# A change to a kernel

A Trainium2 kernel in Tile for eight cores. Each change is traced through the code before it is run; then its result is given, and at the end why.

## The inputs

From the reference program:

~~~python
D_MODEL = 1024
BATCH = 1
SEQ = 1024
DEPTH = 1
CHUNK = 64
HEAD_DIM = 64
POOL_WINDOWS = (2, 4, 8, 16)
POOL_WIDTH = D_MODEL // 4
POOL_GROUP = POOL_WIDTH // len(POOL_WINDOWS)
DSA_WIDTH = 3 * D_MODEL // 8
DSA_HEADS = DSA_WIDTH // HEAD_DIM
FOX_WIDTH = 3 * D_MODEL // 8
FOX_HEADS = FOX_WIDTH // HEAD_DIM
MIX_WIDTH = POOL_WIDTH + DSA_WIDTH + FOX_WIDTH
IDX_HEADS = 8
IDX_DIM = 32
DSA_TOPK_MAX = 256
DSA_QBLOCK = 32
FOX_QBLOCK = 128
RMS_EPS = 1e-6
IN_SIZES = (
    POOL_WIDTH, POOL_WIDTH,
    DSA_WIDTH, DSA_WIDTH, DSA_WIDTH, DSA_WIDTH,
    IDX_HEADS * IDX_DIM, IDX_DIM, IDX_HEADS,
    FOX_WIDTH, FOX_WIDTH, FOX_WIDTH, FOX_WIDTH,
    FOX_HEADS,
)
IN_COLS = 2 * POOL_WIDTH + 4 * DSA_WIDTH + IDX_HEADS * IDX_DIM + IDX_DIM + IDX_HEADS + 4 * FOX_WIDTH + FOX_HEADS
kernel_name = 'hybrid_pool_dsa_fox_chunk_causal'
_drawn_inputs = setup_float32
def setup_float32(seed: int = 0) -> dict:
    key = jax.random.key(0)
    ks = jax.random.split(key, 9)
    x = jax.random.normal(ks[0], (BATCH, SEQ, D_MODEL), jnp.float32)
    w_in = jax.random.normal(ks[1], (DEPTH, D_MODEL, IN_COLS), jnp.float32) * D_MODEL ** -0.5
    norm_g = 1.0 + 0.02 * jax.random.normal(ks[2], (DEPTH, D_MODEL), jnp.float32)
    pool_w = jax.random.normal(ks[3], (DEPTH, len(POOL_WINDOWS), POOL_GROUP, POOL_GROUP), jnp.float32) * POOL_GROUP ** -0.5
    pool_scale = 1.0 + 0.1 * jax.random.normal(ks[4], (DEPTH, POOL_WIDTH), jnp.float32)
    fox_bf = 3.0 + 0.5 * jax.random.normal(ks[5], (DEPTH, FOX_HEADS), jnp.float32)
    w_out = jax.random.normal(ks[6], (DEPTH, MIX_WIDTH, D_MODEL), jnp.float32) * MIX_WIDTH ** -0.5
    final_g = 1.0 + 0.02 * jax.random.normal(ks[7], (D_MODEL,), jnp.float32)
    return {'x': x, 'w_in': w_in, 'norm_g': norm_g, 'pool_w': pool_w, 'pool_scale': pool_scale,
            'fox_bf': fox_bf, 'w_out': w_out, 'final_g': final_g}
def setup_float32(seed=0):
    import zlib
    import numpy as np
    out = dict(_drawn_inputs(seed))
    spreads = {}
    factors = {'norm_g': 5.933, 'fox_bf': 4.402, 'final_g': 2.861}
    for name, (base, spread) in spreads.items():
        noise = np.random.default_rng([zlib.crc32(name.encode()), seed]).standard_normal(out[name].shape)
        drawn = base * np.exp(spread * noise) if base else spread * noise
        out[name] = __import__('jax').numpy.asarray(drawn.astype(out[name].dtype))
    for name, factor in factors.items():
        out[name] = (out[name] * factor).astype(out[name].dtype)
    return out
def setup_inputs():
    return {k: jnp.asarray(v).astype(jnp.bfloat16) for k, v in setup_float32(0).items()}
~~~

## The kernel

This version passes the check below.

~~~python
import contextlib
import numpy as np
from concourse import mybir
import concourse.bass as bass
F32 = mybir.dt.float32
F16 = mybir.dt.float16
BF = mybir.dt.bfloat16
ALU = mybir.AluOpType
ACT = mybir.ActivationFunctionType
GROUPS = [list(range(8))]
NITER = 9
NEG = -30000.0
def input_shard_spec():
    return {}
def _consts():
    p = np.arange(128)
    g, i = p // 16, p % 16
    lim = np.zeros((8, 128, 8), np.float32)
    pool = np.zeros((8, 128, 8, 128), np.float16)
    for c in range(8):
        pos = 128 * g + 16 * c + i
        n = (pos // 64 + 1) * 64
        n2 = 128 * (g + 1)
        lim[c, :, 0] = pos
        lim[c, :, 1] = n
        lim[c, :, 2] = 1024.0 / n2
        nn = np.maximum(n, 257).astype(np.float64)
        hi = np.sqrt(np.maximum(n2 - 256, 0) / 256.0) + 0.02
        lo = -np.sqrt(np.maximum(n2 / (nn - 255) - 1, 0)) - 0.02
        lo = np.where(n > 256, lo, -1.0)
        hi = np.where(n > 256, hi, 1.0)
        lim[c, :, 3] = 1 - 1024.0 / n2
        lim[c, :, 4] = -np.log(hi - lo)
        lim[c, :, 5] = -1024.0 / n2
        lim[c, :, 6] = -lo / (hi - lo)
        lim[c, :, 7] = np.where(n > 256, 3e38, -1e29)
        hpos = 128 * g + 16 * ((c + 7) % 8) + i
        for wi, wd in enumerate((2, 4, 8, 16)):
            cnt = np.minimum(pos + 1, wd).astype(np.float64)
            for s in range(2):
                src = pos if s == 0 else hpos
                d = pos[None, :] - src[:, None]
                m = ((d >= 0) & (d < wd) & (src[:, None] >= 0)) / cnt[None, :]
                if s == 1:
                    m = m * (src[:, None] // 16 == pos[None, :] // 16 - 1)
                else:
                    m = m * (src[:, None] // 16 == pos[None, :] // 16) - np.eye(128)
                pool[c, :, s * 4 + wi, :] = m
    cst = np.zeros((128, 408), np.float32)
    q2 = np.arange(128)
    cst[:, 0:128] = np.eye(128)
    cst[:, 128:256] = (q2[:, None] % 16 == (np.arange(128) // 8)[None, :])
    cst[:, 256:384] = (q2[:, None] <= q2[None, :])
    cst[:, 384:392] = (q2[:, None] // 16 == np.arange(8)[None, :])
    cst[:, 392:408] = (q2[:, None] // 8 == np.arange(16)[None, :])
    return lim, pool, cst
def kernel(tc, ins, outs):
    nc = tc.nc
    x, w_in, norm_g, pool_w = ins["x"], ins["w_in"], ins["norm_g"], ins["pool_w"]
    pool_scale, fox_bf, w_out, final_g = ins["pool_scale"], ins["fox_bf"], ins["w_out"], ins["final_g"]
    out = outs[0]
    lim_t, pool_t, cst_t = _consts()
    lim_d = nc.inline_tensor(lim_t, name="limtab")
    pool_d = nc.inline_tensor(pool_t, name="pooltab")
    one_d = nc.inline_tensor(np.ones((1, 6144), np.float16), name="onetab")
    cst_d = nc.inline_tensor(cst_t.astype(mybir.dt.np(BF)), name="csttab")
    pid = nc.sync.partition_id()
    wv = w_in[0].rearrange("(k p) c -> p k c", p=128)
    ENG = mybir.EngineType
    with contextlib.ExitStack() as es:
        sb = es.enter_context(tc.sbuf_pool(name="sb", bufs=1))
        wk = es.enter_context(tc.sbuf_pool(name="wk", bufs=2))
        ps = es.enter_context(tc.psum_pool(name="ps", bufs=2))
        es.enter_context(tc.manual_schedule())
        def T(shape, dt, name, tag=None):
            if tag:
                return sb.tile(shape, dt, name=name, tag=tag)
            return sb.tile(shape, dt, name=name)
        def big():
            return ps.tile([128, 1024], F32, name="big", tag="big", bufs=3)
        def small(shape=(128, 512), dt=F32):
            return ps.tile(list(shape), dt, name="small", tag="small", bufs=2)
        mm = nc.tensor.matmul
        dma = nc.sync.dma_start
        def later(inst, after):
            tc.add_manual_dep(inst.ins, after.ins.name, mybir.DependencyInfo(mybir.DependencyClass.Sync, mybir.DependencyReason.DATA), reason="later")
        def bcast(dst, src, **kw):
            with tc.collective(replica_groups=GROUPS, shared_outs=[dst], sems=1) as cc:
                o = kw.pop("view", dst)
                cc.remote_dma_broadcast_einops(o, src, remote_sem=cc.sems[0], **kw)
                cc.wait_inc(cc.sems[0], 16, acquire=[dst])
        ROWS = dict(repeat="R (g i) f -> S (R i) g f", sizes=dict(i=16))
        cst = T([128, 408], BF, "cst")
        nc.scalar.dma_start(out=cst[:], in_=cst_d[:, :])
        g8 = T([8, 128], BF, "g8")
        nc.scalar.dma_start(out=g8[:], in_=norm_g[0].rearrange("(k p) -> k p", k=8))
        nc.scalar.preload_act_table_set("natural_log_exp_and_others")
        xo = T([128, 1024], BF, "xo")
        dma(out=xo[:], in_=x[0].rearrange("(g c i) d -> c g i d", g=8, c=8)[bass.ds(pid, 1), :, :, :].rearrange("o g i d -> (o g) i d"))
        widx = T([128, 8, 296], BF, "widx", tag="s_e")
        dma(out=widx[:], in_=wv[:, :, 2048:2344])
        lim = T([128, 8], F32, "lim")
        dma(out=lim[:], in_=lim_d[bass.ds(pid, 1), :, :].rearrange("o p t -> (o p) t"))
        bfB = T([128, 6], BF, "bfB")
        dma(out=bfB[:], in_=fox_bf[0:1, :].broadcast_to([128, 6]))
        wff = T([128, 8, 6], BF, "wff")
        dma(out=wff[:], in_=wv[:, :, 3880:3886])
        wk_ = [T([128, 8, 384], BF, "wk%d" % a, tag="t_wk%d" % a) for a in range(2)]
        wv_ = [T([128, 8, 384], BF, "wv%d" % a, tag="t_wv%d" % a) for a in range(2)]
        wq_ = [T([128, 8, 384], BF, "wq%d" % a, tag="t_wq%d" % a) for a in range(2)]
        wg_ = [T([128, 8, 384], BF, "wg%d" % a) for a in range(2)]
        Qa = [T([67, 6, 128], F16, "QaF"), T([65, 6, 128], F16, "QaD")]
        Kg = [T([67, 128, 6, 8], F16, "KgF", tag="t_kg"), T([65, 128, 6, 8], F16, "KgD")]
        Vg = [T([128, 8, 390], F16, "VgF"), T([128, 8, 390], F16, "VgD")]
        dma(out=wk_[0][:], in_=wv[:, :, 2728:3112])
        dma(out=wq_[0][:], in_=wv[:, :, 2344:2728])
        dma(out=wv_[0][:], in_=wv[:, :, 3112:3496])
        def const(v, name):
            t = T([128, 1], F32, name)
            nc.vector.memset(t[:], v)
            return t
        eps, tiny, forty, one1 = const(1e-6, "eps"), const(1e-20, "tiny"), const(40.0, "forty"), const(1.0, "one1")
        th = const(0.5, "th")
        L = T([128, 1152], F16, "L")
        nc.gpsimd.memset(L[:].bitcast(F32), 0.0)
        key = T([128, 1024], F32, "key", tag="s_c")
        nc.gpsimd.iota(key[:], pattern=[[1, 1024]], base=0, channel_multiplier=0, allow_small_or_imprecise_dtypes=True)
        key8 = T([128, 8], F32, "key8")
        nc.gpsimd.tensor_copy(key8[:], key[:, 0:8])
        idb = cst[:, 0:128]
        idn = T([128, 128], F16, "idn")
        nc.gpsimd.tensor_copy(idn[:], idb)
        id32 = T([128, 128], F32, "id32")
        nc.gpsimd.tensor_copy(id32[:], idb)
        on32 = T([128, 128], F32, "on32")
        nc.gpsimd.memset(on32[:], 1.0)
        sel = T([128, 24], F32, "sel")
        nc.gpsimd.tensor_copy(sel[:], cst[:, 384:408])
        wrm = T([128, 512], F16, "wrm")
        nc.vector.memset(wrm[:], 0.0)
        psc_ = ps.tile([128, 1024], F32, name="score", tag="big", bufs=3)
        def warm(n):
            for _ in range(n):
                mm(psc_[:, 0:512], wrm[:, 0:128], wrm[:], start=True, stop=True)
        warm(8)
        gT = T([128, 8], F32, "gT")
        pg = small([128, 8], BF)
        nc.tensor.transpose(pg[:], g8[:], cst[0:8, 0:8])
        nc.vector.tensor_copy(gT[:], pg[:])
        px = small([128, 8, 128], BF)
        for k in range(8):
            nc.tensor.transpose(px[:, k, :], xo[:, 128 * k:128 * k + 128], idb)
        xg = T([128, 8, 128], F32, "xg", tag="s_f")
        hb = T([128, 8, 128], BF, "hb")
        lb = T([128, 8, 128], BF, "lb")
        HV = [slice(0, 4), slice(4, 8)]
        for s in HV:
            nc.vector.tensor_tensor(out=xg[:, s, :], in0=px[:, s, :], in1=gT[:, s, None].broadcast_to([128, 4, 128]), op=ALU.mult)
        for s in HV:
            nc.scalar.copy(hb[:, s, :], xg[:, s, :])
            nc.vector.tensor_tensor(out=lb[:, s, :], in0=xg[:, s, :], in1=hb[:, s, :], op=ALU.subtract)
        junkA = T([128, 1024], BF, "junkA")
        def rstd(xt, name):
            ss = T([128, 1], F32, "ss" + name)
            nc.scalar.activation(out=junkA[:], in_=xt, func=ACT.Square, accum_out=ss[:])
            nc.scalar.activation(out=ss[:], in_=ss[:], func=ACT.Ln, scale=1.0 / 1024, bias=eps[:])
            r = T([128, 1], F32, "r" + name)
            nc.scalar.activation(out=r[:], in_=ss[:], func=ACT.Exp, scale=-0.5)
            return r
        ro = rstd(xo[:], "o")
        dg = T([128, 128], F32, "dg")
        nc.gpsimd.tensor_scalar(out=dg[:], in0=id32[:], scalar1=ro[:], scalar2=None, op0=ALU.mult)
        addm = T([128, 1024], F32, "addm")
        nc.vector.tensor_scalar(out=addm[:], in0=key[:], scalar1=lim[:, 1:2], scalar2=-1e30, op0=ALU.is_ge, op1=ALU.mult)
        nc.vector.scalar_tensor_tensor(out=addm[:], in0=key[:], scalar=-1e-6, in1=addm[:], op0=ALU.mult, op1=ALU.add)
        def proj_T(w3, pt=None, ts=range(3)):
            pt = pt or small()
            for t in ts:
                for k in range(8):
                    mm(pt[:, 128 * t:128 * t + 128], w3[:, k, 128 * t:128 * t + 128], hT[:, k, :], start=(k == 0), stop=(k == 7))
            return pt
        def kproj(a, pt=None):
            kT = T([64, 16, 6, 8], F16, "kT%d" % a)
            pt = pt or proj_T(wk_[a])
            v = pt[:, 0:384].rearrange("p (t g i) -> p t g i", t=3, i=16)
            d = kT[:].rearrange("p i (t two) g -> p two t g i", two=2)
            nc.scalar.copy(d[:, 0], v[0:64])
            op = nc.scalar.copy(d[:, 1], v[64:128])
            bcast(Kg[a][0:64], kT[:].rearrange("p i h g -> p (i h g)"), view=Kg[a][0:64].rearrange("p (r i) h g -> p r (i h g)", r=8), repeat="R p f -> S p R f")
            return op
        def vproj(a):
            vo = vos[a]
            pv = small()
            for k in range(8):
                mm(pv[:, 0:384], hT[:, k, :], wv_[a][:, k, :], start=(k == 0), stop=(k == 7))
            op = nc.scalar.copy(vo[:, :, 0:64], pv[:, 0:384].rearrange("p (h d) -> p h d", d=64))
            bcast(Vg[a][:], vo[:].rearrange("p h d -> p (h d)"), **ROWS)
            return op
        def qproj(a):
            pt = proj_T(wq_[a])
            v = pt[:, 0:384].rearrange("p (t q) -> p t q", q=128)
            d = Qa[a][0:64].rearrange("p (t two) q -> p two t q", two=2)
            nc.scalar.activation(out=d[:, 0], in_=v[0:64], func=ACT.Copy, scale=0.125)
            return nc.scalar.activation(out=d[:, 1], in_=v[64:128], func=ACT.Copy, scale=0.125)
        pi = small()
        for k in range(8):
            mm(pi[:, 0:296], hb[:, k, :], widx[:, k, :], start=(k == 0), stop=False)
        for k in range(4):
            mm(pi[:, 0:296], lb[:, k, :], widx[:, k, :], start=False, stop=False)
        prb = small()
        mm(prb[:, 0:128], on32[:], dg[:], start=True, stop=True)
        for k in range(4, 8):
            mm(pi[:, 0:296], lb[:, k, :], widx[:, k, :], start=False, stop=(k == 7))
        warm(4)
        rB = T([128, 128], F32, "rB")
        nc.scalar.copy(rB[:], prb[:, 0:128])
        hT = T([128, 8, 128], F16, "hT")
        for s in HV:
            nc.vector.tensor_tensor(out=hT[:, s, :], in0=xg[:, s, :], in1=rB[:, None, :].broadcast_to([128, 4, 128]), op=ALU.mult)
        zi = T([128, 296], F32, "zi")
        nc.scalar.activation(out=zi[:, 256:296], in_=pi[:, 256:296], func=ACT.Copy, scale=ro[:])
        nc.scalar.activation(out=zi[:, 0:256], in_=pi[:, 0:256], func=ACT.Copy, scale=ro[:])
        k3 = T([128, 96], F16, "k3")
        nc.vector.tensor_copy(k3[:, 0:32], zi[:, 256:288])
        nc.vector.tensor_copy(k3[:, 64:96], zi[:, 256:288])
        nc.vector.tensor_tensor(out=k3[:, 32:64], in0=zi[:, 256:288], in1=k3[:, 0:32], op=ALU.subtract)
        pk = small([96, 128], F16)
        nc.tensor.transpose(pk[:], k3[:], idn[:])
        ptk = proj_T(wk_[0], ts=[0, 1])
        k3T = T([96, 128], F16, "k3T")
        k3op = nc.vector.tensor_copy(k3T[:], pk[:])
        ikg = T([96, 8, 128], F16, "ikg")
        bcast(ikg[:], k3T[:], repeat="R p f -> S p R f")
        iqv = zi[:, 0:256].rearrange("p (h d) -> p h d", h=8)
        q3 = T([128, 8, 96], F16, "q3")
        nc.scalar.copy(q3[:, :, 32:64], iqv)
        nc.vector.tensor_copy(q3[:, :, 0:32], iqv)
        nc.vector.tensor_tensor(out=q3[:, :, 64:96], in0=iqv, in1=q3[:, :, 0:32], op=ALU.subtract)
        A = T([128, 16, 8], F32, "A")
        nc.gpsimd.tensor_tensor(
            out=A[:], in0=cst[:, 128:256].rearrange("p (q h) -> p q h", h=8),
            in1=zi[:, None, 288:296].broadcast_to([128, 16, 8]), op=ALU.mult)
        vos = [T([128, 6, 65], F16, "vo%d" % a) for a in range(2)]
        nc.gpsimd.memset(Qa[0][64:67], -1.0)
        for a in range(2):
            nc.gpsimd.memset(Qa[a][64:65].bitcast(F32), 0.0)
            nc.gpsimd.memset(vos[a][:, :, 64:65], 1.0)
        on16 = T([128, 128], F16, "on16")
        nc.gpsimd.memset(on16[:], 1.0)
        PTs = [T([128, 8, 128], F16, "PT%d" % j) for j in range(3)]
        for t in PTs:
            nc.gpsimd.memset(t[:, 4:8, 0:64], 0.0)
        pq2 = big()
        pq = small([96, 8, 128], F16)
        for h in range(8):
            nc.tensor.transpose(pq[:, h, :], q3[:, h, :], idn[:])
        proj_T(wk_[0], ptk, ts=[2])
        pl = pq2
        mm(pl[:, 0:8], A[:].rearrange("p q h -> p (q h)"), sel[:, 0:8], start=True, stop=True)
        iqT = T([96, 128, 8], F16, "iqT", tag="t_iqT")
        nc.scalar.copy(iqT[:, 64:128, :].rearrange("p q h -> p h q"), pq[:, :, 64:128])
        nc.vector.tensor_copy(iqT[:, 0:64, :].rearrange("p q h -> p h q"), pq[:, :, 0:64])
        iwc = T([128, 8], F32, "iwc")
        nc.vector.tensor_copy(iwc[:], pl[:, 0:8])
        nc.vector.tensor_tensor(
            out=L[:].rearrange("p (g c) -> p g c", c=144)[:, :, 0:16],
            in0=sel[:, None, 8:24].broadcast_to([128, 8, 16]), in1=iwc[:, :, None].broadcast_to([128, 8, 16]), op=ALU.mult)
        later(dma(out=wk_[1][:], in_=wv[:, :, 896:1280]), k3op)
        k0op = kproj(0, ptk)
        pff = small()
        for k in range(8):
            mm(pff[:, 0:6], hT[:, k, :], wff[:, k, :], start=(k == 0), stop=(k == 7))
        warm(3)
        u = T([128, 6], F32, "u")
        nc.vector.tensor_tensor(out=u[:], in0=pff[:, 0:6], in1=bfB[:], op=ALU.add)
        ua = T([128, 6], F32, "ua")
        nc.scalar.activation(out=ua[:], in_=u[:], func=ACT.Abs)
        nc.scalar.activation(out=ua[:], in_=ua[:], func=ACT.Exp, scale=-1.0)
        nc.scalar.activation(out=ua[:], in_=ua[:], func=ACT.Ln, bias=one1[:])
        lf = T([128, 6], F32, "lf")
        lfop = nc.vector.scalar_tensor_tensor(out=lf[:], in0=u[:], scalar=0.0, in1=ua[:], op0=ALU.min, op1=ALU.subtract)
        lc = T([128, 2, 8, 6], F32, "lc")
        lfg = lc[:, 0]
        nc.gpsimd.memset(lc[:, 1, 0, :], 0.0)
        bcast(lfg, lf[:], **ROWS)
        def forget_rows():
            for g in range(1, 8):
                nc.gpsimd.tensor_tensor(out=lc[:, 1, g, :], in0=lc[:, 1, g - 1, :], in1=lc[:, 0, g - 1, :], op=ALU.add)
            l16 = T([128, 2, 2, 48], F16, "l16")
            lcv = lc[:].rearrange("p a g h -> p a (g h)")
            nc.gpsimd.tensor_copy(l16[:, 0], lcv)
            nc.gpsimd.tensor_tensor(out=l16[:, 1], in0=lcv, in1=l16[:, 0], op=ALU.subtract)
            pf = small()
            for j in range(4):
                mm(pf[:, 0:48], (cst[:, 256:384], on16[:])[j // 2], l16[:, j % 2, j // 2, :], start=(j == 0), stop=(j == 3))
            Fc = T([128, 48], F32, "Fc")
            F16t = T([128, 2, 48], F16, "F16t")
            nc.scalar.copy(Fc[:].rearrange("p (h g) -> p h g", h=6), pf[:, 0:48].rearrange("p (g h) -> p h g", h=6))
            op = nc.scalar.copy(F16t[:, 0, :], Fc[:])
            nc.gpsimd.tensor_tensor(out=F16t[:, 1, :], in0=Fc[:], in1=F16t[:, 0, :], op=ALU.subtract)
            for a in range(2):
                dma(out=Kg[0][65 + a:66 + a].rearrange("o m h g -> o m (h g)"), in_=F16t[:, a, :])
            return op
        maskC = T([128, 1024], F16, "maskC")
        def dots(g):
            n = 128 * (g + 1)
            pd = big()
            for h0 in range(0, n, 512):
                m = min(512, n - h0)
                rhs = ikg[:].rearrange("p r (g i) -> p g r i", i=16)[:, h0 // 128:(h0 + m) // 128]
                mm(pd[:, h0:h0 + m], iqT[:, 16 * g:16 * g + 16, :].rearrange("p q h -> p (q h)"), rhs, start=True, stop=True)
            R = wk.tile([128, 1024], F16, name="R", tag="R", bufs=3)
            if g % 2 == 1:
                nc.scalar.activation(out=R[:, 0:n], in_=pd[:, 0:n], func=ACT.Relu)
            else:
                nc.vector.tensor_scalar(out=R[:, 0:n], in0=pd[:, 0:n], scalar1=0.0, scalar2=None, op0=ALU.max)
            return R
        def score(g, R):
            n = 128 * (g + 1)
            for h0 in range(0, n, 512):
                m = min(512, n - h0)
                mm(psc_[:, h0:h0 + m], L[:, 128 * g:128 * g + 128], R[:, h0:h0 + m], start=(g == 7), stop=(g == (0 if h0 == 0 else 4)))
        Rs = {7: dots(7), 6: dots(6)}
        mop = nc.vector.tensor_scalar(out=maskC[:], in0=key[:], scalar1=lim[:, 0:1], scalar2=NEG, op0=ALU.is_gt, op1=ALU.mult)
        for w_, c0 in ((wv_[1], 1280), (wg_[1], 3496)):
            later(dma(out=w_[:], in_=wv[:, :, c0:c0 + 384]), mop)
        warm(2)
        for g in range(7, -1, -1):
            score(g, Rs[g])
            if g >= 2:
                Rs[g - 2] = dots(g - 2)
        bst = T([128, 2, 6], F32, "bst")
        for a in range(2):
            nc.vector.bn_stats(out=bst[:, a, :], in_=psc_[:, 512 * a:512 * a + 512])
        mv = T([128, 2], F32, "mv")
        nc.vector.bn_aggr(out=mv[:], in_=bst[:])
        m2 = T([128, 1], F32, "m2")
        va = T([128, 1], F32, "va")
        t1 = T([128, 1], F32, "t1")
        nc.vector.scalar_tensor_tensor(out=m2[:], in0=mv[:, 0:1], scalar=lim[:, 3:4], in1=mv[:, 0:1], op0=ALU.mult, op1=ALU.mult)
        nc.vector.scalar_tensor_tensor(out=va[:], in0=m2[:], scalar=mv[:, 1:2], in1=tiny[:], op0=ALU.add, op1=ALU.max)
        nc.vector.tensor_scalar(out=t1[:], in0=mv[:, 0:1], scalar1=lim[:, 5:6], scalar2=None, op0=ALU.mult)
        nc.scalar.activation(out=va[:], in_=va[:], func=ACT.Ln, scale=lim[:, 2:3])
        rs = T([128, 1], F32, "rs")
        nc.scalar.activation(out=rs[:], in_=va[:], func=ACT.Exp, scale=-0.5, bias=lim[:, 4:5])
        nb = T([128, 1], F32, "nb")
        nc.scalar.activation(out=nb[:], in_=rs[:], func=ACT.Identity, scale=t1[:], bias=lim[:, 6:7])
        sc = T([128, 1024], F32, "sc", tag="s_d")
        nc.vector.tensor_tensor(out=sc[:], in0=psc_[:], in1=addm[:], op=ALU.add)
        u16 = T([128, 1024], F16, "u16")
        nc.scalar.activation(out=u16[:], in_=sc[:], func=ACT.Relu, scale=rs[:], bias=nb[:])
        qproj(0)
        forget_rows()
        v0op = vproj(0)
        later(dma(out=wg_[0][:], in_=wv[:, :, 1664:2048]), v0op)
        for a in range(2):
            dma(out=Kg[a][64:65].rearrange("o m h g -> o (m h g)"), in_=one_d[:, :])
        def late_loads(q1op):
            wp = T([128, 8, 512], BF, "wp")
            later(dma(out=wp[:], in_=wv[:, :, 0:512]), q1op)
            dma(out=wq_[1][:], in_=wv[:, :, 512:896])
            ptab = T([128, 8, 128], F16, "ptab")
            dma(out=ptab[:], in_=pool_d[bass.ds(pid, 1), :, :, :].rearrange("o p s t -> (o p) s t"))
            pw = T([64, 4, 64], BF, "pw")
            dma(out=pw[:], in_=pool_w[0].rearrange("g c d -> c g d"))
            psc = T([64, 256], BF, "psc")
            dma(out=psc[:], in_=pool_scale[0:1, :].broadcast_to([64, 256]))
            wo5 = T([128, 3, 1024], BF, "wo5", tag="t_wk0")
            wo0 = T([128, 2, 1024], BF, "wo0", tag="t_wq0")
            wo2 = T([128, 3, 1024], BF, "wo2", tag="t_wv0")
            wo = [wo0[:, 0], wo0[:, 1], wo2[:, 0], wo2[:, 1], wo2[:, 2], wo5[:, 0], wo5[:, 1], wo5[:, 2]]
            wov = w_out[0].rearrange("(k p) c -> p k c", p=128)
            dma(out=wo5[:], in_=wov[:, 5:8])
            dma(out=wo0[:], in_=wov[:, 0:2])
            dma(out=wo2[:], in_=wov[:, 2:5])
            gF = T([128, 1024], BF, "gF")
            dma(out=gF[:], in_=final_g[:].rearrange("(o d) -> o d", o=1).broadcast_to([128, 1024]))
            return wp, ptab, pw, psc, wo, gF
        mixed = T([128, 1024], F16, "mixed")
        G = T([128, 1024], F16, "G")
        mx = T([128, 12], F32, "mx")
        nm16 = T([128, 12], F16, "nm16")
        junkS = T([128, 1024], BF, "junkS")
        junk16 = T([128, 1024], F16, "junk16")
        def max_S(a, h, mask=None):
            pS = big()
            kk = 67 if a == 0 else 64
            for hf in range(2):
                rhs = Kg[a][0:kk, :, h, 4 * hf:4 * hf + 4].rearrange("p m g -> p g m")
                mm(pS[:, 512 * hf:512 * hf + 512], Qa[a][0:kk, h, :], rhs, start=True, stop=mask is None)
                if mask is not None:
                    mm(pS[:, 512 * hf:512 * hf + 512], idn[:], mask[:, 512 * hf:512 * hf + 512], start=False, stop=True)
            return pS
        def fox_evac(pS):
            S16 = wk.tile([128, 1024], F16, name="S16", tag="S16", bufs=2)
            return S16, nc.scalar.copy(S16[:], pS[:])
        def fox_max(h, S16):
            nc.vector.tensor_scalar(out=junk16[:], in0=S16[:], scalar1=1.0, scalar2=-60000.0, op0=ALU.mult, op1=ALU.max, accum_out=mx[:, h:h + 1])
        def dsa_max(h, pS):
            nc.vector.tensor_tensor_reduce(out=junkS[:], in0=pS[:], in1=maskD[:], op0=ALU.add, op1=ALU.max, scale=1.0, scalar=-1e30, accum_out=mx[:, 6 + h:7 + h])
        def negmax(a, h0, n):
            j0 = 6 * a + h0
            nc.vector.tensor_scalar(out=nm16[:, j0:j0 + n], in0=mx[:, j0:j0 + n], scalar1=-1.0, scalar2=None, op0=ALU.mult)
            pm = small()
            for j in range(n):
                mm(pm[64:65, 128 * j:128 * j + 128], nm16[:, j0 + j:j0 + j + 1], idn[:], start=True, stop=True)
            nc.scalar.copy(Qa[a][64:65, h0:h0 + n, :], pm[64:65, 0:128 * n].rearrange("p (h q) -> p h q", q=128))
        def att_S(a, h, mask):
            pS = big()
            kk = 67 if a == 0 else 65
            for kb in range(8):
                q0 = 0 if kb < 4 else 64
                o = kb * 128 if kb < 4 else 512 + (kb - 4) * 64
                w = 128 - q0
                mm(pS[:, o:o + w], Kg[a][0:kk, :, h, kb], Qa[a][0:kk, h, q0:128], start=True, stop=False)
                m1 = min(128, 16 * (kb + 1)) if a == 0 else 128
                mm(pS[:, o:o + m1 - q0], mask[:, 128 * kb:128 * kb + 128], idn[:, q0:m1], start=False, stop=True)
            return pS
        cnt = [0]
        def att_E(pS):
            pt = PTs[cnt[0] % 3]
            cnt[0] += 1
            nc.scalar.activation(out=pt[:, 0:4, :], in_=pS[:, 0:512].rearrange("p (k q) -> p k q", q=128), func=ACT.Exp)
            nc.scalar.activation(out=pt[:, 4:8, 64:128], in_=pS[:, 512:768].rearrange("p (k q) -> p k q", q=64), func=ACT.Exp)
            return pt
        def att_V(a, h, pt, po):
            for kb in range(8):
                mm(po[:, 65 * h:65 * h + 65], pt[:, kb, :], Vg[a][:, kb, 65 * h:65 * h + 65], start=(kb == 0), stop=(kb == 7))
        def att_fin(po, c0):
            rv = T([128, 6], F32, "rv%d" % c0)
            pv = po[:, 0:390].rearrange("p (h e) -> p h e", e=65)
            nc.vector.reciprocal(rv[:, :, None], pv[:, :, 64:65])
            o = T([128, 6, 64], F16, "o%d" % c0)
            nc.vector.tensor_tensor(out=o[:], in0=pv[:, :, 0:64], in1=rv[:, :, None].broadcast_to([128, 6, 64]), op=ALU.mult)
            return o
        def gate(o, c0, eng):
            eng.tensor_tensor(out=mixed[:, c0:c0 + 384], in0=o[:].rearrange("p h d -> p (h d)"), in1=G[:, c0:c0 + 384], op=ALU.mult)
        def silu_1(pz, c0, n):
            gr = wk.tile([128, 768], F32, name="gr", tag="gr", bufs=1)
            ge = wk.tile([128, 768], F32, name="ge", tag="ge", bufs=1)
            gh = wk.tile([128, 768], F16, name="gh", tag="gh", bufs=1)
            nc.scalar.activation(out=gr[:, 0:n], in_=pz, func=ACT.Relu, bias=forty[:])
            nc.scalar.copy(gh[:, 0:n], pz)
            return gr, ge, gh, c0, n
        def silu_2(t):
            gr, ge, gh, c0, n = t
            nc.scalar.activation(out=ge[:, 0:n], in_=gr[:, 0:n], func=ACT.Exp, scale=-1.0, bias=forty[:])
        def silu_3(t):
            gr, ge, gh, c0, n = t
            gs = wk.tile([128, 768], F16, name="gs", tag="gs", bufs=1)
            nc.scalar.activation(out=ge[:, 0:n], in_=ge[:, 0:n], func=ACT.Ln, bias=one1[:])
            nc.scalar.activation(out=gs[:, 0:n], in_=ge[:, 0:n], func=ACT.Exp, scale=-1.0)
            nc.gpsimd.tensor_tensor(out=G[:, c0:c0 + n], in0=gh[:, 0:n], in1=gs[:, 0:n], op=ALU.mult)
        def gates():
            pgz = big()
            for (o0, n0, wt) in ((0, 384, lambda k: wg_[0][:, k, :]), (384, 128, lambda k: wg_[1][:, k, 0:128]), (512, 256, lambda k: wg_[1][:, k, 128:384])):
                for k in range(8):
                    mm(pgz[:, o0:o0 + n0], hT[:, k, :], wt(k), start=(k == 0), stop=(k == 7))
            return pgz
        def pool_1():
            ppv = small()
            for k in range(8):
                mm(ppv[:], hT[:, k, :], wp[:, k, :], start=(k == 0), stop=(k == 7))
            pvs = T([128, 256], F16, "pvs")
            nc.scalar.copy(pvs[:], ppv[:, 0:256])
            t = silu_1(ppv[:, 256:512], 0, 256)
            pvg = T([128, 8, 256], F16, "pvg")
            bcast(pvg[:], pvs[:], repeat="R p f -> S p R f")
            pvh = T([128, 256], F16, "pvh")
            hbk = (pid + 7) % 8
            dma(out=pvh[:], in_=pvg[:, bass.ds(hbk, 1), :].rearrange("p o f -> p (o f)"))
            pws = T([64, 256], F16, "pws")
            nc.gpsimd.tensor_tensor(out=pws[:], in0=pw[:].rearrange("p g d -> p (g d)"), in1=psc[:], op=ALU.mult)
            silu_2(t)
            silu_3(t)
            return pvs, pvh, pws
        cn = T([128, 1], F32, "cn")
        ta = T([128, 1], F32, "ta")
        w = 0.5
        S16s = {}
        for it in range(NITER):
            w *= 0.5
            nc.vector.tensor_scalar(out=junk16[:], in0=u16[:], scalar1=th[:], scalar2=0.0, op0=ALU.is_ge, op1=ALU.add, accum_out=cn[:])
            nc.vector.tensor_scalar(out=ta[:], in0=cn[:], scalar1=256.0, scalar2=2 * w, op0=ALU.is_ge, op1=ALU.mult)
            step, op = (w, ALU.subtract) if it < NITER - 1 else (2.0 ** -11, ALU.add)
            nc.vector.scalar_tensor_tensor(out=th[:], in0=ta[:], scalar=step, in1=th[:], op0=op, op1=ALU.add)
            if it == 0:
                S16s[0] = fox_evac(max_S(0, 0, maskC))[0]
                S16s[1] = fox_evac(max_S(0, 1, maskC))[0]
            if 1 <= it <= 6:
                fox_max(it - 1, S16s[it - 1])
            if it == 1:
                kproj(1)
            if it == 2:
                vproj(1)
            if it <= 4 and it >= 1:
                S16s[it + 1], sop = fox_evac(max_S(0, it + 1, maskC))
            if it == 2:
                pgz = gates()
                zt = silu_1(pgz[:, 0:768], 256, 768)
            if it == 3:
                silu_2(zt)
                wp, ptab, pw, psc, wo, gF = late_loads(sop)
            if it == 4:
                negmax(0, 0, 3)
                poF = small()
                pts = [att_E(att_S(0, 0, maskC))]
                silu_3(zt)
            if it == 6:
                negmax(0, 3, 3)
            if 5 <= it:
                h = it - 4
                pts.append(att_E(att_S(0, h, maskC)))
                att_V(0, h - 1, pts[h - 1], poF)
        c16 = T([128, 1024], F16, "c16")
        nc.vector.tensor_scalar(out=c16[:], in0=u16[:], scalar1=th[:], scalar2=0.0, op0=ALU.is_ge, op1=ALU.add, accum_out=cn[:])
        pts.append(att_E(att_S(0, 5, maskC)))
        qproj(1)
        att_V(0, 4, pts[4], poF)
        att_V(0, 5, pts[5], poF)
        w2 = T([128, 1024], F32, "w2", tag="s_c")
        nc.vector.scalar_tensor_tensor(out=w2[:], in0=c16[:], scalar=-1e30, in1=sc[:], op0=ALU.mult, op1=ALU.add)
        oh = T([128, 8], F32, "oh")
        rj = T([128, 1], F32, "rj")
        nc.vector.tensor_scalar(out=rj[:], in0=cn[:], scalar1=-1.0, scalar2=255.0, op0=ALU.mult, op1=ALU.add)
        nc.vector.tensor_scalar(out=rj[:], in0=rj[:], scalar1=7.0, scalar2=0.0, op0=ALU.min, op1=ALU.max)
        m8 = T([128, 8], F32, "m8")
        nc.vector.max(out=m8[:], in_=w2[:])
        nc.vector.tensor_scalar(out=oh[:], in0=key8[:], scalar1=rj[:], scalar2=None, op0=ALU.is_equal)
        tau = T([128, 1], F32, "tau")
        oj = T([128, 8], F32, "oj")
        nc.vector.tensor_tensor_reduce(out=oj[:], in0=oh[:], in1=m8[:], op0=ALU.mult, op1=ALU.add, scale=1.0, scalar=0.0, accum_out=tau[:])
        nc.vector.tensor_scalar(out=tau[:], in0=tau[:], scalar1=-1e29, scalar2=lim[:, 7:8], op0=ALU.max, op1=ALU.min)
        maskD = T([128, 1024], F16, "maskD")
        nc.vector.tensor_scalar(out=maskD[:], in0=sc[:], scalar1=tau[:], scalar2=NEG, op0=ALU.is_lt, op1=ALU.mult)
        mT = T([128, 8, 128], F16, "mT", tag="t_iqT")
        def mix_T(k0, k1):
            pt = small([128, 8, 128], F16)
            for k in range(k0, k1):
                nc.tensor.transpose(pt[:, k, :], mixed[:, 128 * k:128 * k + 128], idn[:])
            nc.scalar.copy(mT[:, k0:k1, :], pt[:, k0:k1, :])
        def out_mm(py2, k0, k1):
            for hf in range(2):
                for k in range(k0, k1):
                    mm(py2[:, 512 * hf:512 * hf + 512], mT[:, k, :], wo[k][:, 512 * hf:512 * hf + 512], start=False, stop=(k == 4))
        oF = att_fin(poF, 640)
        gate(oF, 640, nc.gpsimd)
        poD = small()
        pS = {0: max_S(1, 0), 1: max_S(1, 1)}
        pvs, pvh, pws = pool_1()
        pts = {}
        for h in range(6):
            dsa_max(h, pS[h])
            negmax(1, h, 1)
            if h + 2 < 6:
                pS[h + 2] = max_S(1, h + 2)
            if h == 4:
                mix_T(5, 8)
            pts[h] = att_E(att_S(1, h, maskD))
            if h >= 1:
                att_V(1, h - 1, pts[h - 1], poD)
            if h == 2:
                ppT = small()
                for w in range(4):
                    mm(ppT[0:64, 128 * w:128 * w + 128], pvs[:, 64 * w:64 * w + 64], ptab[:, w, :], start=True, stop=False)
                    mm(ppT[0:64, 128 * w:128 * w + 128], pvh[:, 64 * w:64 * w + 64], ptab[:, 4 + w, :], start=False, stop=True)
                pT = T([64, 512], F16, "pT")
                nc.scalar.copy(pT[:], ppT[0:64, :])
            if h == 3:
                py = small()
                for w in range(4):
                    mm(py[:, 64 * w:64 * w + 64], pT[:, 128 * w:128 * w + 128], pws[:, 64 * w:64 * w + 64], start=True, stop=True)
                nc.vector.tensor_tensor(out=mixed[:, 0:256], in0=py[:, 0:256], in1=G[:, 0:256], op=ALU.mult)
        mix_T(0, 2)
        py2 = big()
        for hf in range(2):
            mm(py2[:, 512 * hf:512 * hf + 512], idn[:], xo[:, 512 * hf:512 * hf + 512], start=True, stop=False)
        out_mm(py2, 5, 8)
        att_V(1, 5, pts[5], poD)
        out_mm(py2, 0, 2)
        gate(att_fin(poD, 256), 256, nc.vector)
        mix_T(2, 5)
        out_mm(py2, 2, 5)
        ry = rstd(py2[:], "y")
        y = T([128, 1024], F32, "y", tag="s_e")
        nc.vector.tensor_tensor(out=y[:], in0=py2[:], in1=gF[:], op=ALU.mult)
        yo = T([128, 1024], BF, "yo")
        nc.vector.tensor_scalar(out=yo[:], in0=y[:], scalar1=ry[:], scalar2=None, op0=ALU.mult)
        ya = T([128, 8, 1024], BF, "ya", tag="t_kg")
        bcast(ya[:], yo[:], repeat="R p f -> S p R f")
        for c in range(8):
            eng = nc.sync if c % 2 == 0 else nc.scalar
            eng.dma_start(out=out[0].rearrange("(g c i) d -> c g i d", g=8, c=8)[c], in_=ya[:, c, :])
~~~

## The check

Each version is built for the chip and then run in the instruction-level simulator with its race detector on. The run must end, and the outputs must be finite and agree with the reference within bounds. A version can fail by a data race, a semaphore race, a deadlock, NaN or inf, wrong values, a read of memory that it has not written, or a refusal by the build. The simulator fills memory that was never written with NaN and refuses most reads of bytes that still belong to an earlier tile. Tile gives a tile its slot at its first write; tiles of one tag take their slots in the order in which the code first writes them, while other ready work may be reordered; a deadlock over slots is found when the kernel is built.

## Change 1, to the kernel above

~~~diff
--- before.py
+++ after.py
@@ -114,6 +114,8 @@
         Vg = [T([128, 8, 390], F16, "VgF"), T([128, 8, 390], F16, "VgD")]
         dma(out=wk_[0][:], in_=wv[:, :, 2728:3112])
         dma(out=wq_[0][:], in_=wv[:, :, 2344:2728])
+        for a in range(2):
+            dma(out=Kg[a][64:65].rearrange("o m h g -> o (m h g)"), in_=one_d[:, :])
         dma(out=wv_[0][:], in_=wv[:, :, 3112:3496])
         def const(v, name):
             t = T([128, 1], F32, name)
@@ -200,8 +202,11 @@
             pt = proj_T(wq_[a])
             v = pt[:, 0:384].rearrange("p (t q) -> p t q", q=128)
             d = Qa[a][0:64].rearrange("p (t two) q -> p two t q", two=2)
-            nc.scalar.activation(out=d[:, 0], in_=v[0:64], func=ACT.Copy, scale=0.125)
-            return nc.scalar.activation(out=d[:, 1], in_=v[64:128], func=ACT.Copy, scale=0.125)
+            for j in range(2):
+                if a == 0:
+                    nc.vector.tensor_scalar(out=d[:, j], in0=v[64 * j:64 * j + 64], scalar1=0.125, scalar2=None, op0=ALU.mult)
+                else:
+                    nc.scalar.activation(out=d[:, j], in_=v[64 * j:64 * j + 64], func=ACT.Copy, scale=0.125)
         pi = small()
         for k in range(8):
             mm(pi[:, 0:296], hb[:, k, :], widx[:, k, :], start=(k == 0), stop=False)
@@ -295,9 +300,9 @@
                 mm(pf[:, 0:48], (cst[:, 256:384], on16[:])[j // 2], l16[:, j % 2, j // 2, :], start=(j == 0), stop=(j == 3))
             Fc = T([128, 48], F32, "Fc")
             F16t = T([128, 2, 48], F16, "F16t")
-            nc.scalar.copy(Fc[:].rearrange("p (h g) -> p h g", h=6), pf[:, 0:48].rearrange("p (g h) -> p h g", h=6))
-            op = nc.scalar.copy(F16t[:, 0, :], Fc[:])
-            nc.gpsimd.tensor_tensor(out=F16t[:, 1, :], in0=Fc[:], in1=F16t[:, 0, :], op=ALU.subtract)
+            nc.vector.tensor_copy(Fc[:].rearrange("p (h g) -> p h g", h=6), pf[:, 0:48].rearrange("p (g h) -> p h g", h=6))
+            nc.vector.tensor_copy(F16t[:, 0, :], Fc[:])
+            op = nc.vector.tensor_tensor(out=F16t[:, 1, :], in0=Fc[:], in1=F16t[:, 0, :], op=ALU.subtract)
             for a in range(2):
                 dma(out=Kg[0][65 + a:66 + a].rearrange("o m h g -> o m (h g)"), in_=F16t[:, a, :])
             return op
@@ -322,7 +327,7 @@
                 mm(psc_[:, h0:h0 + m], L[:, 128 * g:128 * g + 128], R[:, h0:h0 + m], start=(g == 7), stop=(g == (0 if h0 == 0 else 4)))
         Rs = {7: dots(7), 6: dots(6)}
         mop = nc.vector.tensor_scalar(out=maskC[:], in0=key[:], scalar1=lim[:, 0:1], scalar2=NEG, op0=ALU.is_gt, op1=ALU.mult)
-        for w_, c0 in ((wv_[1], 1280), (wg_[1], 3496)):
+        for w_, c0 in ((wv_[1], 1280), (wg_[1], 3496), (wg_[0], 1664)):
             later(dma(out=w_[:], in_=wv[:, :, c0:c0 + 384]), mop)
         warm(2)
         for g in range(7, -1, -1):
@@ -350,35 +355,34 @@
         u16 = T([128, 1024], F16, "u16")
         nc.scalar.activation(out=u16[:], in_=sc[:], func=ACT.Relu, scale=rs[:], bias=nb[:])
         qproj(0)
-        forget_rows()
-        v0op = vproj(0)
-        later(dma(out=wg_[0][:], in_=wv[:, :, 1664:2048]), v0op)
-        for a in range(2):
-            dma(out=Kg[a][64:65].rearrange("o m h g -> o (m h g)"), in_=one_d[:, :])
-        def late_loads(q1op):
-            wp = T([128, 8, 512], BF, "wp")
-            later(dma(out=wp[:], in_=wv[:, :, 0:512]), q1op)
-            dma(out=wq_[1][:], in_=wv[:, :, 512:896])
-            ptab = T([128, 8, 128], F16, "ptab")
+        fop = forget_rows()
+        wp = T([128, 8, 512], BF, "wp")
+        later(dma(out=wp[:], in_=wv[:, :, 0:512]), fop)
+        vproj(0)
+        kproj(1)
+        vproj(1)
+        def load_q1(after):
+            later(dma(out=wq_[1][:], in_=wv[:, :, 512:896]), after)
             dma(out=ptab[:], in_=pool_d[bass.ds(pid, 1), :, :, :].rearrange("o p s t -> (o p) s t"))
-            pw = T([64, 4, 64], BF, "pw")
             dma(out=pw[:], in_=pool_w[0].rearrange("g c d -> c g d"))
-            psc = T([64, 256], BF, "psc")
             dma(out=psc[:], in_=pool_scale[0:1, :].broadcast_to([64, 256]))
+        ptab = T([128, 8, 128], F16, "ptab")
+        pw = T([64, 4, 64], BF, "pw")
+        psc = T([64, 256], BF, "psc")
+        gF = T([128, 1024], BF, "gF")
+        def load_out(after):
             wo5 = T([128, 3, 1024], BF, "wo5", tag="t_wk0")
             wo0 = T([128, 2, 1024], BF, "wo0", tag="t_wq0")
             wo2 = T([128, 3, 1024], BF, "wo2", tag="t_wv0")
-            wo = [wo0[:, 0], wo0[:, 1], wo2[:, 0], wo2[:, 1], wo2[:, 2], wo5[:, 0], wo5[:, 1], wo5[:, 2]]
             wov = w_out[0].rearrange("(k p) c -> p k c", p=128)
-            dma(out=wo5[:], in_=wov[:, 5:8])
+            later(dma(out=wo5[:], in_=wov[:, 5:8]), after)
             dma(out=wo0[:], in_=wov[:, 0:2])
             dma(out=wo2[:], in_=wov[:, 2:5])
-            gF = T([128, 1024], BF, "gF")
             dma(out=gF[:], in_=final_g[:].rearrange("(o d) -> o d", o=1).broadcast_to([128, 1024]))
-            return wp, ptab, pw, psc, wo, gF
+            return [wo0[:, 0], wo0[:, 1], wo2[:, 0], wo2[:, 1], wo2[:, 2], wo5[:, 0], wo5[:, 1], wo5[:, 2]]
         mixed = T([128, 1024], F16, "mixed")
         G = T([128, 1024], F16, "G")
-        mx = T([128, 12], F32, "mx")
+        mx = T([128, 18], F32, "mx")
         nm16 = T([128, 12], F16, "nm16")
         junkS = T([128, 1024], BF, "junkS")
         junk16 = T([128, 1024], F16, "junk16")
@@ -397,10 +401,15 @@
         def fox_max(h, S16):
             nc.vector.tensor_scalar(out=junk16[:], in0=S16[:], scalar1=1.0, scalar2=-60000.0, op0=ALU.mult, op1=ALU.max, accum_out=mx[:, h:h + 1])
         def dsa_max(h, pS):
-            nc.vector.tensor_tensor_reduce(out=junkS[:], in0=pS[:], in1=maskD[:], op0=ALU.add, op1=ALU.max, scale=1.0, scalar=-1e30, accum_out=mx[:, 6 + h:7 + h])
+            for hf in range(2):
+                c = slice(512 * hf, 512 * hf + 512)
+                mm(pS[:, c], Qa[1][0:64, h, :], Kg[1][0:64, :, h, 4 * hf:4 * hf + 4].rearrange("p m g -> p g m"), start=True, stop=True)
+                nc.vector.tensor_tensor_reduce(out=junkS[:, c], in0=pS[:, c], in1=maskD[:, c], op0=ALU.add, op1=ALU.max, scale=1.0, scalar=-1e30, accum_out=mx[:, 6 + 6 * hf + h:7 + 6 * hf + h])
+            nc.vector.tensor_scalar(out=nm16[:, 6 + h:7 + h], in0=mx[:, 6 + h:7 + h], scalar1=mx[:, 12 + h:13 + h], scalar2=-1.0, op0=ALU.max, op1=ALU.mult)
         def negmax(a, h0, n):
             j0 = 6 * a + h0
-            nc.vector.tensor_scalar(out=nm16[:, j0:j0 + n], in0=mx[:, j0:j0 + n], scalar1=-1.0, scalar2=None, op0=ALU.mult)
+            if a == 0:
+                nc.vector.tensor_scalar(out=nm16[:, j0:j0 + n], in0=mx[:, j0:j0 + n], scalar1=-1.0, scalar2=None, op0=ALU.mult)
             pm = small()
             for j in range(n):
                 mm(pm[64:65, 128 * j:128 * j + 128], nm16[:, j0 + j:j0 + j + 1], idn[:], start=True, stop=True)
@@ -462,7 +471,7 @@
             for k in range(8):
                 mm(ppv[:], hT[:, k, :], wp[:, k, :], start=(k == 0), stop=(k == 7))
             pvs = T([128, 256], F16, "pvs")
-            nc.scalar.copy(pvs[:], ppv[:, 0:256])
+            pvop = nc.scalar.copy(pvs[:], ppv[:, 0:256])
             t = silu_1(ppv[:, 256:512], 0, 256)
             pvg = T([128, 8, 256], F16, "pvg")
             bcast(pvg[:], pvs[:], repeat="R p f -> S p R f")
@@ -471,9 +480,7 @@
             dma(out=pvh[:], in_=pvg[:, bass.ds(hbk, 1), :].rearrange("p o f -> p (o f)"))
             pws = T([64, 256], F16, "pws")
             nc.gpsimd.tensor_tensor(out=pws[:], in0=pw[:].rearrange("p g d -> p (g d)"), in1=psc[:], op=ALU.mult)
-            silu_2(t)
-            silu_3(t)
-            return pvs, pvh, pws
+            return pvs, pvh, pws, pvop, t
         cn = T([128, 1], F32, "cn")
         ta = T([128, 1], F32, "ta")
         w = 0.5
@@ -485,38 +492,39 @@
             step, op = (w, ALU.subtract) if it < NITER - 1 else (2.0 ** -11, ALU.add)
             nc.vector.scalar_tensor_tensor(out=th[:], in0=ta[:], scalar=step, in1=th[:], op0=op, op1=ALU.add)
             if it == 0:
-                S16s[0] = fox_evac(max_S(0, 0, maskC))[0]
-                S16s[1] = fox_evac(max_S(0, 1, maskC))[0]
-            if 1 <= it <= 6:
-                fox_max(it - 1, S16s[it - 1])
-            if it == 1:
-                kproj(1)
-            if it == 2:
-                vproj(1)
-            if it <= 4 and it >= 1:
-                S16s[it + 1], sop = fox_evac(max_S(0, it + 1, maskC))
-            if it == 2:
                 pgz = gates()
                 zt = silu_1(pgz[:, 0:768], 256, 768)
+                S16s[0], sop = fox_evac(max_S(0, 0, maskC))
+                load_q1(sop)
+                S16s[1] = fox_evac(max_S(0, 1, maskC))[0]
+            if it >= 3:
+                fox_max(it - 3, S16s[it - 3])
+                if it <= 6:
+                    S16s[it - 1] = fox_evac(max_S(0, it - 1, maskC))[0]
             if it == 3:
                 silu_2(zt)
-                wp, ptab, pw, psc, wo, gF = late_loads(sop)
             if it == 4:
+                silu_3(zt)
+                pvs, pvh, pws, pvop, zt = pool_1()
+                wo = load_out(pvop)
+            if it == 5:
                 negmax(0, 0, 3)
                 poF = small()
                 pts = [att_E(att_S(0, 0, maskC))]
+                silu_2(zt)
                 silu_3(zt)
-            if it == 6:
+            if it == 8:
                 negmax(0, 3, 3)
-            if 5 <= it:
-                h = it - 4
+            if 6 <= it:
+                h = it - 5
                 pts.append(att_E(att_S(0, h, maskC)))
                 att_V(0, h - 1, pts[h - 1], poF)
         c16 = T([128, 1024], F16, "c16")
         nc.vector.tensor_scalar(out=c16[:], in0=u16[:], scalar1=th[:], scalar2=0.0, op0=ALU.is_ge, op1=ALU.add, accum_out=cn[:])
-        pts.append(att_E(att_S(0, 5, maskC)))
         qproj(1)
-        att_V(0, 4, pts[4], poF)
+        for h in (4, 5):
+            pts.append(att_E(att_S(0, h, maskC)))
+            att_V(0, h - 1, pts[h - 1], poF)
         att_V(0, 5, pts[5], poF)
         w2 = T([128, 1024], F32, "w2", tag="s_c")
         nc.vector.scalar_tensor_tensor(out=w2[:], in0=c16[:], scalar=-1e30, in1=sc[:], op0=ALU.mult, op1=ALU.add)
@@ -546,14 +554,13 @@
         oF = att_fin(poF, 640)
         gate(oF, 640, nc.gpsimd)
         poD = small()
-        pS = {0: max_S(1, 0), 1: max_S(1, 1)}
-        pvs, pvh, pws = pool_1()
+        pM = big()
         pts = {}
+        dsa_max(0, pM)
         for h in range(6):
-            dsa_max(h, pS[h])
+            if h < 5:
+                dsa_max(h + 1, pM)
             negmax(1, h, 1)
-            if h + 2 < 6:
-                pS[h + 2] = max_S(1, h + 2)
             if h == 4:
                 mix_T(5, 8)
             pts[h] = att_E(att_S(1, h, maskD))
~~~

### Trace

1. The diff, in order.
 - The ones rows `Kg[a][64:65]` are loaded early.
 - `qproj` writes Qa[0] on VectorE and no longer returns an instruction.
 - `forget_rows` evacuates `pf` on VectorE.
 - `wg_[0]` is loaded after `mop`.
 - `wp` is loaded after `fop`; `kproj(1)` and `vproj(1)` run before the search.
 - `late_loads` becomes `load_q1` and `load_out`.
 - `mx` grows to 18 columns; `dsa_max` does its own matmuls into one `pM`, by halves.
 - `pool_1` returns `pvop` and `t`, and is called at it 4.
 - The search loop is re-timed: gates at it 0, fox max at it 3 to 8, attention from it 5.
 - The tail runs heads 4 and 5 of fox; the DSA loop looks one head ahead.

2. Ones rows. `one_d` has 6144 elements and `o (m h g)` is 128·6·8 = 6144. Could the broadcasts overwrite row 64? `kproj` targets `Kg[a][0:64]`, and the forget rows go to 65 and 66. Partitions are disjoint, and the first readers (`max_S(0, 0)`, `att_S(1, 0)`) come later as tracked readers. KgF is the first user of `t_kg`; `ya` is still last. Closed.

3. `qproj(0)` on VectorE. `v[64*j:64*j+64]` is [64,3,128] fp32 in PSUM; `d[:, j]` is [64,3,128] F16 in SBUF, partitions 0 to 63. One PSUM input is legal and the narrow output is in SBUF, so the 4-byte PSUM write rule is not touched. The start moves from 64 to 0, both quadrant starts. Does anyone use the lost return value? The calls `qproj(0)` and `qproj(1)` are bare statements. The value 0.125·z is the same.

4. `forget_rows`. Fc, then F16t[:,0], then F16t[:,1] now run on one engine. The Trainium skill warns that a same-engine read after write on VectorE needs a semaphore; these are tile accesses, for which Tile emits the waits. Only the first copy reads PSUM. `fop` is the last subtraction, so `later(wp, fop)` has a real instruction.

5. Can the moved loads form a cycle on the sync queue? Order: wg and wv1 loads (wait `mop`, early VectorE), F16t rows, wp (waits `fop`), then wq_[1] (waits `sop`). `sop` needs `max_S(0,0)`, which needs Kg rows 65 and 66, Qa[0] and `maskC`; on PE it follows `gates()`, which needs both wg tiles. All of those loads are issued before wq_[1]. Then `pvh` waits the pvg broadcast, which needs `wp`, issued earlier. `wo5` waits `pvop`, again `wp`. No instruction waits on a later sync load.

6. Names. `load_q1` uses `ptab`, `pw`, `psc`, assigned before its call at it 0. `load_out` uses `gF`, assigned outside, and returns `wo` at it 4; `out_mm` reads it after. `pool_1` finds `wp`, `pw`, `psc`, written by earlier loads. The reused tags t_wk0, t_wq0 and t_wv0 have last readers `proj_T(wk_[0])`, `qproj(0)` and `vproj(0)`, all issued earlier; wo5 is 3·1024·2 = 6144 bytes, as is 8·384·2.

7. Early `kproj(1)` and `vproj(1)`: wk_[1] is loaded after `k3op` and wv_[1] after `mop`, both ahead. `vos[1]` column 64 is set to one earlier. Small tiles pass through two slots: qproj(0), pf, pv0, pt1, pv1; each is read by an instruction that precedes the next need in its own engine's order. The collective order (V0, K1, V1, pool) is unchanged and the same on all cores.

8. Loop by hand.
 - it 0: `pgz`, S(0) and S(1) take three big slots; `psc_` is finished after `sc`.
 - it 3: `fox_max(0)`, then S16s[2] takes the slot of S16s[0].
 - it 6: `fox_max(3)`, then S16s[5].
 - it 8: `fox_max(5)`.
 Is a head's row 64 of Qa[0] overwritten before its max pass? `negmax(0,0,3)` at it 5 writes heads 0 to 2, whose `max_S` ran by it 3. `negmax(0,3,3)` at it 8 writes heads 3 to 5, whose last `max_S(0,5)` was at it 6. mx columns 0 to 2 are ready at it 5 and 3 to 5 at it 8, before each use. Attention at it 8 takes h = 3, after the second negmax. Closed.

9. pts: it 5 gives 0; it 6 gives 1 and V0; it 7 gives 2 and V1; it 8 gives 3 and V2; the tail gives 4, V3, 5, V4, V5. PT index h%3 is rewritten three heads later, after its V read was issued. `poF` holds one small slot from it 6; negmax's pm and `qproj(1)` use the other.

10. Silu tiles with bufs=1. The first set is finished by `silu_3(zt)` at it 4, before `pool_1` opens the second; its ppv slot frees after the pvs copy, Relu and gh copy. The second `silu_2`, `silu_3` at it 5 write G[:, 0:256], read at h = 3. No read of the first set follows the second's first write.

11. `dsa_max`. Half hf fills columns 512·hf of `pM`, one bank each, from g = 4·hf to 4·hf+3 in "g m" order, the order of maskD's 128·kb + m. Accumulators: hf 0 at 6+h, hf 1 at 12+h, the last being column 17 of 18. nm16[6+h] = max(a, b)·(−1), a pointer plus an immediate. `negmax` for a = 1 skips its own product and reads that column, written one head before. Row 64 of Qa[1] is outside the 0:64 contraction.

12. Does PE writing `pM` for h+1 collide with VectorE reading h? The Trainium skill makes same bank and quadrant by two engines an error, reads included. Both go through one tile, so the second matmul on a bank waits for that bank's reduce; the other bank is separate. For a cycle: PE at h = 4 issues dsa_max(5) before pm(4); VectorE runs dsa_max(4) (issued at h = 3) before the `py` product, and PE issues `py` after it. Both orders agree. `pM` holds one big slot until h = 4; att_S uses the other two, and py2 gets one later.

13. The DSA small slots: `poD` is first written at h = 1 and holds one; pm, ppT, py and mix_T rotate through the other, each read before the next is required. mx grows by 24 bytes; no other tile is new.

14. Weighing: no fault was found. The riskiest new access is the repeated PE write of `pM` behind VectorE's reads, closed by the reduce on the same tile's bank that each matmul must follow; next is the Qa[0] row 64 order, closed by negmax at it 5 and 8. The forecast is that the version passes.

Verdict before the run: it passes the check (chance of passing: 85 in 100).

### Result

The version passed the check.

## Why change 1 passed

A near version read memory that it had not written, or went out of bounds:

~~~text
concourse.bass_interp.WorkerFailure: Worker process crashed during simulation: 2 (exit code 1), 3 (exit code 1), 4 (exit code 1), 5 (exit code 1), 6 (exit code 1), 8 (exit code 1)
Worker 2 raised RuntimeError: Attempt to read data for sbuf tensor pw_538 (id: 94) accessed memory that's uninitialized
(The other workers' errors are in this exception's `raised`, and on stderr.)
~~~

From that version to this one:

~~~diff
--- before.py
+++ after.py
@@ -364,4 +364,7 @@
         def load_q1(after):
             later(dma(out=wq_[1][:], in_=wv[:, :, 512:896]), after)
+            dma(out=ptab[:], in_=pool_d[bass.ds(pid, 1), :, :, :].rearrange("o p s t -> (o p) s t"))
+            dma(out=pw[:], in_=pool_w[0].rearrange("g c d -> c g d"))
+            dma(out=psc[:], in_=pool_scale[0:1, :].broadcast_to([64, 256]))
         ptab = T([128, 8, 128], F16, "ptab")
         pw = T([64, 4, 64], BF, "pw")
@@ -369,12 +372,9 @@
         gF = T([128, 1024], BF, "gF")
         def load_out(after):
-            later(dma(out=ptab[:], in_=pool_d[bass.ds(pid, 1), :, :, :].rearrange("o p s t -> (o p) s t")), after)
-            dma(out=pw[:], in_=pool_w[0].rearrange("g c d -> c g d"))
-            dma(out=psc[:], in_=pool_scale[0:1, :].broadcast_to([64, 256]))
             wo5 = T([128, 3, 1024], BF, "wo5", tag="t_wk0")
             wo0 = T([128, 2, 1024], BF, "wo0", tag="t_wq0")
             wo2 = T([128, 3, 1024], BF, "wo2", tag="t_wv0")
             wov = w_out[0].rearrange("(k p) c -> p k c", p=128)
-            dma(out=wo5[:], in_=wov[:, 5:8])
+            later(dma(out=wo5[:], in_=wov[:, 5:8]), after)
             dma(out=wo0[:], in_=wov[:, 0:2])
             dma(out=wo2[:], in_=wov[:, 2:5])
~~~

`pool_1` moves from after the search loop to it 4. Its line `nc.gpsimd.tensor_tensor(out=pws[:], in0=pw[:]..., in1=psc[:], op=ALU.mult)` reads `pw` and `psc`, so both must be written by code that stands before that call. They are: `load_q1(sop)` is called at it 0, and it holds `dma(out=pw[:], ...)` and `dma(out=psc[:], ...)`. The read then depends on a write already in the program, and Tile supplies the wait. `ptab` is loaded there too, although its first read is only at h = 2.

The near version held these three loads in `load_out`, and its diff leaves the call lines alone: `pvs, pvh, pws, pvop, zt = pool_1()` comes first, `wo = load_out(pvop)` second. There the read of `pw` precedes every write of it in the code. The message names `pw_538` as uninitialized, which is exactly this read; `psc`, in the same instruction, had the same fault but is not named. The rule comes from the check: memory that was never written may as a rule not be read. Tile draws a read's dependencies from the accesses traced before it, so it cannot make a read wait for a write that the code places later.

In the first kernel the same read was safe because `late_loads(sop)` ran at it 3 and `pool_1` after the loop.

The trace in hindsight. Step 6 decided it: it has `load_q1` called at it 0 and says that `pool_1` "finds `wp`, `pw`, `psc`, written by earlier loads". That is true, though the lines are not quoted, and the last step ranks `pM` as the riskiest access instead of this read.

Step 13 is false in "no other tile is new": `pM = big()` is a new PSUM tile, in the existing tag `big` in place of the `pS` tiles.

The pass settles, for the simulator, the order of the small and big slots, the sync queue and the reuse of `pM`. It does not settle them on a chip (not run).

To carry over. When a function that reads loaded tiles is called earlier, find for each tile the call that issues its load and check that this call, not merely the function's definition, stands before the read.
